# A change to a kernel

A Trainium2 kernel in raw Bass. Each change is traced through the code before it is run; then its result is given, and at the end why.

## The inputs

From the reference program:

~~~python
D_MODEL = 1024
BATCH = 1
SEQ = 512
DEPTH = 1
EPS = 1e-6
A_GROUPS = 8
A_GROUP_DIM = D_MODEL // A_GROUPS
A_WIDTH = A_GROUPS * A_GROUP_DIM
CHUNK = 128
B_HEADS = 8
B_HEAD_DIM = D_MODEL // 16
B_V_DIM = 2 * B_HEAD_DIM
QK_WIDTH = B_HEADS * 2 * B_HEAD_DIM
B_WIDTH = B_HEADS * B_V_DIM
Q_BLOCK = 128
IN_COLS = 2 * A_WIDTH + 2 * QK_WIDTH + B_WIDTH
N_GROUPS = 4
EXPERTS_PER_GROUP = 8
N_EXPERTS = N_GROUPS * EXPERTS_PER_GROUP
TOP_K = 2
D_EXPERT = D_MODEL // 4
MOE_BLOCK = 128
MEM_LEN = 256
HEAD_DIM = 64
NSA_HEADS = 8
NSA_GROUPS = 2
NSA_HPG = NSA_HEADS // NSA_GROUPS
NSA_WIDTH = NSA_HEADS * HEAD_DIM
KV_WIDTH = NSA_GROUPS * HEAD_DIM
CMP_BLOCK = 32
CMP_STRIDE = 16
CMP_HIDDEN = 256
SLC_BLOCK = 64
SLC_TOPK = 16
WINDOW = 512
NSA_Q_BLOCK = 64
FORCE = 1e6
CONV_WIDTH = 512
CONV_KSIZE = 31
MEM_HEADS = 4
MEM_HEAD_DIM = 128
MEM_WIDTH = MEM_HEADS * MEM_HEAD_DIM
N_BRANCH = 3
D_FF = -(-8 * D_MODEL // (3 * 256)) * 256
RMS_EPS = 1e-6
LN_EPS = 1e-5
def setup_inputs(seed=0):
    out = dict(first_inputs(seed))
    for name, value in second_inputs(seed + 1).items():
        if name != "x":
            out[name + "_2"] = value
    return out
def setup_inputs(seed=0):
    import zlib
    import numpy as np
    out = dict(_drawn_inputs(seed))
    spreads = {}
    factors = {'v_norm_g': 3.743,
     'b_s': 2.961,
     'q_norm_g': 4.238,
     'k_norm_g': 2.86,
     'lambda_k1': 5.195,
     'lambda_q2': 5.584,
     'sub_norm_g': 3.944,
     'b_gate': 3.786,
     'b_rg': 5.837,
     'b_re': 4.757,
     'norm_mix_2': 8.0,
     'nsa_qk_norm_2': 8.0,
     'cmp_pos_2': 46.296,
     'conv_b_2': 47.61,
     'conv_ln_g_2': 40.009,
     'conv_ln_b_2': 198.599,
     'norm_mem_2': 8.0,
     'mem_qk_norm_2': 8.0,
     'norm_ffn_2': 14.405}
    for name, (base, spread) in spreads.items():
        noise = np.random.default_rng([zlib.crc32(name.encode()), seed]).standard_normal(out[name].shape)
        drawn = base * np.exp(spread * noise) if base else spread * noise
        out[name] = __import__('jax').numpy.asarray(drawn.astype(out[name].dtype))
    for name, factor in factors.items():
        out[name] = (out[name] * factor).astype(out[name].dtype)
    return out
~~~

## The kernel

This version passes the check below. Parts that the changes do not touch are left out, as marked.

~~~python
from contextlib import ExitStack
import numpy as np
import concourse.bass as bass
from concourse import mybir
ALU = mybir.AluOpType
ACT = mybir.ActivationFunctionType
F32 = mybir.dt.float32
AX = mybir.AxisListType.X
P = 128
D = 1024
T = 512
KD = D // P
NT = T // P
HEADS1 = 8
EXPERTS, GROUPS, EPG, DFE = 32, 4, 8, 256
FE = DFE // P
MEM = 256
NCMP = T // 16 - 1
CMPF = 2
LP = 16
CONVT = 4
# ... lines 22 to 42 left out
C0 = {}
NCHUNK = 0
for _name, _n in COUNTS:
    C0[_name] = NCHUNK
    NCHUNK += _n
MOE0, MOE1 = C0["moe"], C0["moe"] + EXPERTS * CPE
CMP0, CMP1 = C0["cmp"], C0["cmp"] + 8
# ... lines 50 to 90 left out
def block_program(nc, xT, memT, stream, small, rows, outT, cT_dram, x_dram, gates_dram, tok_dram):
    with ExitStack() as ctx:
# ... lines 93 to 96 left out
        psum = ctx.enter_context(nc.psum_tensor("psum", [P, 8, 512], F32))
# ... lines 98 to 110 left out
        ones = sb("ones", [P, P])
# ... lines 112 to 117 left out
        root = sb("root", [P, 2, 512])
        eps = sb("eps", [P, 2])
# ... lines 120 to 133 left out
        csq = sb("csq", [64, 64])
        ztmp = area[:, 54, :]
        loads = [sem(f"ring{i}") for i in range(R)]
        weights_used = sem("weights_used")
        w_hi, w_lo = sem("w_hi"), sem("w_lo")
        x_in, params_in, mem_in = sem("x_in"), sem("params_in"), sem("mem_in")
# ... lines 140 to 182 left out
        before = row[:, 256:384]
# ... lines 184 to 186 left out
        for part in ("sq", "sum", "root", "out"):
            st["norm" + part] = sem(f"norm_{part}")
# ... lines 189 to 194 left out
        S = lambda name: st[name]
        HB = {"qk": 0, "kv": 16, "q2": 18, "km": 26}
        NB = {"n1": 0, "nx": 1, "nm": 2, "nf": 3}
# ... lines 198 to 215 left out
        def q2_entries():
            return ([(C0["q2"] + j, (HH, HL), T, Q2 + j, kgs[:, 1:2], ones64, 1.0 / 64) for j in range(4)]
                    + [(C0["q2"] + 4 + j, (HH, HL), T, QM + j, kgs[:, 2:3], ones, 1.0 / P) for j in range(4)])
        km_tiles = area[:, KM:KM + 2, :].rearrange("p a (b n) -> p (a b) n", n=MEM)
        mem_tiles = area[:, MEMT:MEMT + 4, :].rearrange("p a (b n) -> p (a b) n", n=MEM)
        def mem_part(base, k):
            return tr(base + k // 2)[:, MEM * (k % 2):MEM * (k % 2) + MEM]
        mem_sq = area[:, SCR2:SCR2 + 4, :].rearrange("p a (b n) -> p (a b) n", n=MEM)
# ... lines 224 to 254 left out
        TURNED = {"diff": (1,), "mem": (0,)}
        PRE = {"diff": "d", "nsa": "n", "mem": "m"}
# ... lines 257 to 269 left out
        def _(sp):
# ... lines 271 to 288 left out
            for c in range(R, R + PLAIN):
                sp.wait_ge(weights_used, c - R + 1)
# ... lines 291 to 294 left out
            sp.wait_ge(weights_used, MOE0)
# ... lines 296 to 299 left out
            with sp.Fori(0, (MOE1 - MOE0) // RM - 1) as t:
                for i in range(R):
                    sp.wait_ge(weights_used, t * RM + (MOE0 + i + 1))
                    load(t * RM + (MOE0 + RM + i), (MOE0 + i) % R)
                for x in range(3):
                    sp.wait_ge(weights_used, t * RM + (MOE0 + R + 2 * x + 2))
                    load_two(t * RM + (MOE0 + RM + R + 2 * x), x)
            for c in range(MOE1, MOE1 + R):
                sp.wait_ge(weights_used, c - RM + 1)
# ... lines 309 to 313 left out
        def _(pool):
# ... lines 315 to 422 left out
            pool.wait_ge(S("conv_u"), CONVT)
# ... lines 424 to 442 left out
        def _(pe):
            def wait_chunk(c):
                pe.wait_ge(w_lo, split_no(c) + 1)
            def mm(out, lhsT, rhs, first, last):
                return nc.tensor.matmul(out, lhsT, rhs, start=first, stop=last)
# ... lines 448 to 453 left out
            def by_tile(c, bank, rhs, n=T, off=0, nk=KD, used=True):
# ... lines 455 to 457 left out
                if used:
                    ins.then_inc(weights_used, 1)
# ... lines 460 to 470 left out
            def norm_sum(name, sq, n=T, bank=7):
                for k in range(KD):
                    pe.wait_ge(S("normsq"), KD * NB[name] + k + 1)
                    ins = mm(psum[:, bank, 0:n], ones[:], sq(k), k == 0, k == KD - 1)
                ins.then_inc(S("normsum"), 1)
            def token_major(c, banks, lhs, nt, ready):
                for kp in range(4):
# ... lines 478 to 485 left out
                    ins.then_inc(weights_used, 1)
            def normed(name, entries, lag=2, prior=None):
                n_e, b0 = len(entries), HB[name]
                for j in range(n_e + lag):
                    if j < n_e:
                        c, base, n, _, _, _, _ = entries[j]
                        if j >= 4:
                            pe.wait_ge(S("hdout"), b0 + j - 3)
                        elif prior is not None:
                            prior(j)
                        by_tile(c, j % 4, rhs_of(base), n)
                    if j >= lag:
                        jj = j - lag
                        n, mat = entries[jj][2], entries[jj][5]
                        pe.wait_ge(S("hdsq"), b0 + jj + 1)
                        if jj >= 2:
                            pe.wait_ge(S("hdroot"), b0 + jj - 1)
                        mm(psum[:, 4 + jj % 2, 0:n], mat[:], area[:, (SCR if name == "qk" else SCR2) + jj % 2, 0:n],
                           True, True).then_inc(
                            S("hdsum"), 1)
            def attention(kind, fill=None):
                units, maps = score_items(kind)
                a, nm, nt = PRE[kind], len(maps), len(TURNED[kind])
# ... lines 509 to 552 left out
            def waited(hi, lo, ready, base, do):
                def of(k):
                    if do:
                        pe.wait_ge(ready, base + k + 1)
# ... lines 557 to 566 left out
            ins.then_inc(S("normsum"), 1)
            spread_rstd(1)
            for kp in range(PLAIN):
# ... lines 570 to 576 left out
                ins.then_inc(weights_used, 1)
            for kp in range(PLAIN, 4):
# ... lines 579 to 585 left out
                ins.then_inc(weights_used, 1)
# ... lines 587 to 609 left out
            def gate1(u):
# ... lines 611 to 618 left out
                if half:
                    ins.then_inc(weights_used, 1)
            attention("diff", fill=gate1)
            def spread(lo, hi):
                for h in range(lo, hi):
                    if h >= 4:
                        pe.wait_ge(S("on_norm"), h - 3)
                    mm(psum[:, 4 + h % 4, :], area[0:8, PT + 2 + h // 4, P * (h % 4):P * (h % 4) + P],
                       root[0:8, 0, :], True, True).then_inc(S("on_bc"), 1)
            pe.wait_ge(S("ya_split"), 8)
            for m in range(KD):
# ... lines 630 to 638 left out
                elif m >= 4:
# ... lines 640 to 654 left out
            for m in range(2):
                k = KD - 1
                mm3(psum[:, m, :], parts(C0["out1"] + m, P * k, P * k + P), (tr(MGH + k), tr(MGL + k)), False,
                    True).then_inc(weights_used, 1)
# ... lines 659 to 663 left out
            def x1_sums(k, last):
                for t in range(NT):
                    ins = mm(psum[:, 7, 256 + t:257 + t], tile(SQ1 + k)[:, P * t:P * t + P], ones[:, 0:1], False,
# ... lines 667 to 691 left out
            for n in range(6):
                mm(psum[:, 4, :], ones[:], dist[:].bitcast(F32), True, True)
# ... lines 694 to 697 left out
            for j in range(NT - 1):
                n = NT - 1 - j
                ins = mm(psum[:, 5, 32 + 32 * j:128].rearrange("p (i e) -> p i e", i=n), ones[:],
                         M[:, j:j + 1, :].to_broadcast([P, n, EXPERTS]), False, j == NT - 2)
            ins.then_inc(S("pos_mm"), 1)
            for j in range(NT):
                ins = mm(psum[:, 6, 0:32], ones[:], M[:, j, :], j == 0, j == NT - 1)
            ins.then_inc(S("pos_mm"), 1)
            def turn_sel(g, p, bank):
                for i in range(NT):
                    ins = nc.tensor.transpose(psum[:, bank, P * i:P * i + P],
                                              sel[:, i, P * p:P * p + P].bitcast(F32), ident[:])
                ins.then_inc(S("sp_t"), 1)
            def weigh(g, p, bank, at, first=0):
                for i in range(NT):
                    ins = mm(psum[:, bank, at + first:at + WCOL], sel[:, i, P * p:P * p + P].bitcast(F32),
# ... lines 714 to 718 left out
            def gathered():
# ... lines 720 to 722 left out
                def turn_rows(g, p, half):
# ... lines 724 to 726 left out
                    elif p or g == 1:
# ... lines 728 to 733 left out
                def scatter(g, half, m):
# ... lines 735 to 739 left out
                    elif g or half or m >= 2:
# ... lines 741 to 746 left out
                def opening(n):
# ... lines 748 to 755 left out
                    elif n == 3:
# ... lines 757 to 761 left out
                    elif n == 5:
# ... lines 763 to 767 left out
                    elif 6 <= n < 10:
# ... lines 769 to 773 left out
                    elif n == 10 or n == 11:
# ... lines 775 to 777 left out
                def unit(g, n):
# ... lines 779 to 781 left out
                    elif n < 4:
# ... lines 783 to 791 left out
                    elif n < 8:
# ... lines 793 to 798 left out
                    elif n < 12:
# ... lines 800 to 802 left out
                    elif n < 16:
                        scatter(g, 0, 2 * n - 24)
                        scatter(g, 0, 2 * n - 23)
                def between(g, p, step):
                    if p == 0 and step in (1, 4, 7):
                        unit(g, step // 3)
                    elif p and step in (1, 4, 7, 10):
                        unit(g, 4 * p - 1 + step // 3)
                def first(g, p, kps):
                    for kp in kps:
                        w = [chunk(g, GC["h", p] + 2 * kp + ex) for ex in range(2)]
                        for k in (2 * kp, 2 * kp + 1):
                            if k == 0 or k == 4:
                                pe.wait_ge(S("sp_gd" if k else "sp_ga"), PAIRS * g + p + 1)
                            for ex in range(2):
# ... lines 818 to 821 left out
                                if k == 2 * kp + 1:
                                    ins.then_inc(weights_used, 1)
                            between(g, p, k)
                def turn(g, p):
                    pe.wait_ge(S("sp_hid"), g * PAIRS + p + 1)
                    for f in range(FE):
                        ins = nc.tensor.transpose(psum[:, 2, P * f:P * f + P],
                                                  root[:, 0, 256 * (p % 2) + P * f:256 * (p % 2) + P * f + P],
                                                  ident[:])
                    ins.then_inc(S("sp_T"), 1)
                def second(g, p):
# ... lines 833 to 837 left out
                    for f in range(FE):
                        w = [chunk(g, GC["w", p] + 2 * f + ex) for ex in range(2)]
                        for half in range(2):
                            for ex in range(2):
# ... lines 842 to 844 left out
                                if half:
                                    ins.then_inc(weights_used, 1)
# ... lines 847 to 863 left out
            def dense():
# ... lines 865 to 867 left out
                mm(psum[:, 5, :], ones[:], tile(SQ1), True, False)
                mm(psum[:, 5, :], ones[:], tile(SQ1 + KD - 1), False, True).then_inc(S("fb_sum"), 1)
# ... lines 870 to 874 left out
                with pe.Fori(0, GROUPS) as g:
                    for step, p in SEQ:
                        if step == "h":
                            pe.wait_ge(S("fb_hid"), g * (EPG * FE) + (2 * FE * p + 1))
                            pe.wait_ge(S("fb_add"), g * (PAIRS * KD) + (KD * max(p - 1, 0) + 1))
                            for kp in range(4):
                                for ex in range(2):
# ... lines 882 to 889 left out
                                    ins.then_inc(weights_used, 1)
                        else:
                            pe.wait_ge(S("fb_hid"), g * (EPG * FE) + (2 * FE * min(p + 2, PAIRS) + 1))
                            w2s = {}
                            for m in range(KD):
                                pe.wait_ge(S("fb_add"), g * (PAIRS * KD) + max(KD * p + m - 4 + 2, 1))
                                for x in range(4):
# ... lines 897 to 902 left out
                                    if m == KD - 1:
                                        ins.then_inc(weights_used, 1)
# ... lines 905 to 920 left out
            for k in range(KD):
                pe.wait_ge(S("normsq"), KD * NB["nx"] + k + 1)
                ins = token_sums(tile(Q2 + k), k, k == KD - 1)
            ins.then_inc(S("normsum"), 1)
            spread_rstd(2)
            for kp in range(2):
                c = C0["vsw"] + kp
                wait_chunk(c)
                for t in range(NT):
                    for kk in range(4):
                        k = 4 * kp + kk
                        if t == 0:
                            pe.wait_ge(S("normout"), KD * NB["nx"] + k + 1)
                        ins = mm3(psum[:, t, 0:256], tokens(HH, HL)(k, t), parts(c, 256 * kk, 256 * kk + 256),
                                  k == 0, k == KD - 1)
                ins.then_inc(weights_used, 1)
# ... lines 937 to 944 left out
            normed("kv", kv_entries())
            for j in range(2):
                by_tile(C0["kv2"] + 2 + j, 2 + j, rhs_of((HH, HL)))
            pe.wait_ge(S("hdout"), HB["kv"] + 2)
            for c in range(CONVT):
                if c >= 2:
                    pe.wait_ge(S("conv_u"), c - 1)
                for w in range(2):
                    by_tile(C0["conv"] + 2 * c + w, 4 + 2 * (c % 2) + w, rhs_of((HH, HL)))
            pe.wait_ge(S("kv_raw"), 2)
            cw2 = sml[:, S0["cw2"][0]:S0["cw2"][1]].rearrange("p (k f n) -> p k f n", k=2, f=CMPF)
            for kv in range(2):
                pe.wait_ge(S("kv_xp"), 4 * kv + 4)
                for q in range(4):
                    c = CMP0 + 4 * kv + q
                    pe.wait_ge(loads[c % R], 16 * landed(c))
                    for l in range(4):
                        for f in range(CMPF):
                            ins = mm(psum[:, 2 * kv + f, 0:2 * NCMP],
                                     ring[:, c % R, 256 * l + P * f:256 * l + P * f + P],
                                     xp_raw[kv][:, 2 * NCMP * (4 * q + l):2 * NCMP * (4 * q + l + 1)],
# ... lines 966 to 971 stand in the diff
            for g in range(2):
                for f in range(CMPF):
# ... lines 974 to 985 stand in the diff
                c = C0["vm"] + kp
                wait_chunk(c)
                for t in range(2):
                    for kk in range(2):
                        k = 2 * kp + kk
                        ins = mm3(psum[:, 6 + t, :], tuple(mem_part(b, k)[:, P * t:P * t + P] for b in (MEMH, MEML)),
                                  parts(c, 512 * kk, 512 * kk + 512), k == 0, k == KD - 1)
                ins.then_inc(weights_used, 1)
            pe.wait_ge(S("hdout"), HB["km"] + 4)
            pe.wait_ge(S("vm_out"), 2)
            def gate2(n, ks):
                c = C0["gate2"] + n
                if 0 in ks:
                    wait_chunk(c)
                    if n:
                        pe.wait_ge(S("gate_raw"), 2 * KD + n)
                for k in ks:
                    ins = mm3(psum[:, 7, :], parts(c, P * k, P * k + P), (tr(HH + k), tr(HL + k)), k == 0, k == KD - 1)
                if KD - 1 in ks:
                    ins.then_inc(weights_used, 1)
            def nsa_scores(u):
# ... lines 1007 to 1025 left out
            def nsa_turn(u, x):
# ... lines 1027 to 1034 left out
                else:
                    ins = nc.tensor.transpose(psum[0:NCMP, 4 + x % 2, 0:P], nsa_cprob(u)[:, x - 4, :], ident[:])
# ... lines 1037 to 1071 left out
            for c in range(CONVT):
                ins = mm(psum[:, 6, :], ones[:], tile(CV + c), c == 0, c == CONVT - 1)
            ins.then_inc(S("ln_sum"), 1)
            def branch(p, e):
# ... lines 1076 to 1084 left out
                ins = by_tile(c, n % 8, lambda k: (tr(src[0][k]), tr(src[1][k])), off=off, nk=4, used=False)
                if merge_freed(p, m, br):
                    ins.then_inc(weights_used, 1)
# ... lines 1088 to 1092 left out
            for c in range(CONVT):
                pe.wait_ge(S("ln_sq"), c + 1)
                ins = mm(psum[:, 7, :], ones[:], tile(SCR2 + c), c == 0, c == CONVT - 1)
# ... lines 1096 to 1115 left out
            for m in range(2):
                k = KD - 1
                mm3(psum[:, m, :], parts(C0["out2"] + m, P * k, P * k + P), (tr(MGH2[k]), tr(GATES2[1][k])), False,
                    True).then_inc(weights_used, 1)
# ... lines 1120 to 1124 left out
            token_sums(tile(SCR2), 0, True).then_inc(S("normsum"), 1)
            spread_rstd(3)
            for half in range(2):
                if half:
                    pe.wait_ge(S("xf_out"), KD)
                else:
                    for e in range(3):
                        wait_chunk(C0["ffn0"] + e)
                    for k in range(KD):
                        pe.wait_ge(S("normout"), KD * NB["nf"] + k + 1)
                        for e in range(3):
                            ins = mm3(psum[:, e, :], parts(C0["ffn0"] + e, P * k, P * k + P), (tr(FFH + k), tr(FFL + k)),
                                      k == 0, k == KD - 1)
                            if k == KD - 1:
                                ins.then_inc(weights_used, 1)
# ... lines 1140 to 1145 left out
                for f in range(FH):
# ... lines 1147 to 1155 left out
                    if f < FH - 1:
                        ins.then_inc(weights_used, 1)
                    elif half == 0:
                        pe.wait_ge(S("xf_out"), KD)
                        pe.sem_inc(weights_used, 1)
        @block.scalar
        def _(act):
            def A(out, in_, f, bias=0.0, scale=1.0, accum=None):
                if accum is not None:
                    return nc.scalar.activation(out, in_, f, bias=bias, scale=scale, accum_out=accum)
                return nc.scalar.activation(out, in_, f, bias=bias, scale=scale)
            used = [0]
            def high(c):
                act.wait_ge(loads[c % R], 16 * landed(c))
                A(ring_hi[:, c % RS, :], ring[:, c % R, :], ACT.Copy).then_inc(w_hi, 1)
            def follow(n):
                for q in range(used[0] + 1, n + 1):
                    act.wait_ge(weights_used, q)
                    c = q - 1 + RS
                    if c < MOE0 or MOE1 <= c < CMP0 or CMP1 <= c < NCHUNK:
                        high(c)
                used[0] = max(used[0], n)
            def norm(name, src, sq, n=T, ready=None, bank=7, then=None):
                for k in range(KD):
                    if ready is not None:
                        ready(k)
                    A(sq(k), src(k), ACT.Square).then_inc(S("normsq"), 1)
                if then is not None:
                    then()
                act.wait_ge(S("normsum"), NB[name] + 1)
                if n == T and name != "n2":
                    A(root[:, 1, 0:NT], psum[:, 0:NT, 0], ACT.Sqrt, bias=eps[:, 0:1], scale=1.0 / D).then_inc(
                        S("normroot"), 1)
                    return
                A(root[:, 0, 0:n], psum[:, bank, 0:n], ACT.Sqrt, bias=eps[:, 0:1], scale=1.0 / D).then_inc(
                    S("normroot"), 1)
            def normed(name, entries, lag=1):
                b0 = HB[name]
                for j in range(len(entries) + lag):
                    if j < len(entries):
                        c, _, n, _, _, _, _ = entries[j]
                        follow(c + 1)
                        if j >= 2:
                            act.wait_ge(S("hdsum"), b0 + j - 1)
                        A(tile((SCR if name == "qk" else SCR2) + j % 2, n), psum[:, j % 4, 0:n], ACT.Square).then_inc(S("hdsq"), 1)
                    if j >= lag:
                        jj = j - lag
                        n, inv = entries[jj][2], entries[jj][6]
                        act.wait_ge(S("hdsum"), b0 + jj + 1)
                        if jj >= 2:
                            act.wait_ge(S("hdout"), b0 + jj - 1)
                        A(root[:, jj % 2, 0:n], psum[:, 4 + jj % 2, 0:n], ACT.Sqrt, bias=eps[:, 0:1],
                          scale=inv).then_inc(S("hdroot"), 1)
            def attention(kind, fill=None):
                units, maps = score_items(kind)
                a, nm, nt = PRE[kind], len(maps), len(TURNED[kind])
                for u in range(len(units) + 3):
                    if fill is not None:
                        fill(u)
                    if u < len(units):
                        h, i = units[u]
                        for mi, m in enumerate(maps):
                            t = u * nm + mi
                            n = att_map(kind, h, i, m)[2]
                            act.wait_ge(S(a + "nm"), t + 1)
                            if t >= 6 and kind == "diff":
                                act.wait_ge(S("dt"), (t - 6) // 2 + 1)
                            elif t >= SLOTS_P[kind] and kind == "mem":
# ... lines 1224 to 1241 left out
            A(flag[0:1, 1:2], eps[0:1, 0:1], ACT.Sqrt)
            norm("n1", lambda k: tile(X0 + k), lambda k: tile(SCR + k),
                 ready=lambda k: act.wait_ge(S("x_rest") if k else x_in, 8 * KD) if k % 4 == 0 else None)
            act.sem_inc(w_hi, PLAIN)
            for c in range(PLAIN, RS):
                high(c)
            act.wait_ge(S("n1_pair"), 6)
            for hf in range(2):
                follow(C0["va"] + 4 * hf + 4)
                for t in range(NT):
                    if hf:
                        act.wait_ge(S("va_ss"), t + 1)
                    A(tile(SCR + t), psum[:, 4 * hf + t, :], ACT.Square).then_inc(S("va_sq"), 1)
                act.wait_ge(S("va_ss"), 4 * hf + 4)
                A(vss[:, 4 * hf:4 * hf + 4, :], vss[:, 4 * hf:4 * hf + 4, :], ACT.Sqrt, eps[:, 0:1], 1.0 / P).then_inc(
                    S("va_root"), 1)
            for j in range(8):
                follow(C0["u"] + j + 1)
                A(tile(U + j), psum[:, j % 4, :], ACT.Copy).then_inc(S("u_out"), 1)
            vb = flat(VB, NT * D).rearrange("p (t n) -> p t n", t=NT)
            for hf in range(2):
                follow(C0["vb"] + 4 * hf + 4)
                for t in range(NT):
                    A(vb[:, t, 512 * hf:512 * hf + 512], psum[:, 4 * hf + t, :], ACT.Copy).then_inc(S("v_out"), 1)
            normed("qk", qk_entries())
            act.wait_ge(S("lam_e"), 5)
            A(lamt[:, 2:4], lamt[:, 0:2], ACT.Exp).then_inc(S("lam_e"), 1)
            def gate1(u):
                if u % 2 == 0 and 2 <= u <= 4 * KD:
                    n = u // 2 - 1
                    act.wait_ge(weights_used, C0["gate1"] + n + 1)
# ... lines 1273 to 1275 left out
                    follow(C0["gate1"] + n + 1)
                elif u % 2 and 3 <= u:
# ... lines 1278 to 1282 left out
            for j in range(8):
                act.wait_ge(S("dov"), j + 1)
                A(tile(ONSQ[j]), tile(Q + j), ACT.Square).then_inc(S("onsq"), 1)
# ... lines 1286 to 1290 left out
            follow(C0["merge1"] + 1)
            act.wait_ge(S("onsum"), 8)
            A(root[0:8, 0, :], psum[0:8, 6, :], ACT.Sqrt, eps[0:8, 0:1], 1.0 / P).then_inc(S("onroot"), 1)
            act.wait_ge(S("gates_in0"), 16 * 2 * KD)
            for j in range(2):
                for m in range(KD):
                    t = tile((GA1, GB1)[j] + m)
                    A(t, t, ACT.Sigmoid, par("bgate", 8 * j + m)).then_inc(S("g1_act"), 1)
                    follow(C0["merge1"] + KD * j + m + 1)
# ... lines 1300 to 1304 left out
            def after_out1(k):
                follow(C0["out1"] + k + 1)
                act.wait_ge(S("x_added"), k + 1)
            def preload(f, at):
                A(flag[0:1, at:at + 1], eps[0:1, 0:1], f)
# ... lines 1310 to 1318 left out
            for m in range(KD - 1):
                after_out1(m)
                A(tile(SQ1 + m), tile(X + m), ACT.Square).then_inc(S("x1_sq"), 1)
# ... lines 1322 to 1324 left out
            preload(ACT.Sqrt, 2)
            after_out1(KD - 1)
            A(tile(SQ1 + KD - 1), tile(X + KD - 1), ACT.Square).then_inc(S("x1_sq"), 1)
            x1_rows(KD - 2)
            act.wait_ge(S("lg_mm"), 1)
            A(rs[:, 8, :], psum[:, 7, 256:260], ACT.Sqrt, eps[:, 0:1], 1.0 / D).then_inc(S("rt_root"), 1)
# ... lines 1331 to 1337 left out
            def turned_sel(g, p, bank):
                act.wait_ge(S("sp_t"), g * PAIRS + p + 1)
                A(selT[g % 2][:, p, :], psum[:, bank, :], ACT.Copy).then_inc(S("sp_selT"), 1)
            def gathered():
# ... lines 1342 to 1345 left out
                def silu(g, p):
                    act.wait_ge(weights_used, g * CPG + (C0["moe"] + GC["h", p] + 8))
# ... lines 1348 to 1351 left out
                    A(root[:, 0, 256 * (p % 2):256 * (p % 2) + 256], psum[:, p % 2, 0:256], ACT.Silu, 0.0,
                      rsl[g % 2][:, p:p + 1]).then_inc(S("sp_silu"), 1)
                def high(g, p):
                    act.wait_ge(weights_used, g * CPG + (C0["moe"] + GC["w", p] + 4))
                    A(yt_hi[:, p, :].rearrange("p (a b) -> p a b", a=2), psum[:, 3:5, :], ACT.Copy).then_inc(
                        S("sp_yh"), 1)
# ... lines 1358 to 1364 left out
                high(0, 0)
# ... lines 1366 to 1371 left out
                high(0, 1)
# ... lines 1373 to 1375 left out
                high(0, 2)
                high(0, 3)
                for g in range(1, GROUPS):
# ... lines 1379 to 1386 left out
                    high(g, 0)
# ... lines 1388 to 1394 left out
                    high(g, 1)
# ... lines 1396 to 1398 left out
                    high(g, 2)
                    high(g, 3)
            def dense():
                act.wait_ge(S("fb_sum"), 1)
                A(root[:, 0, :], psum[:, 5, :], ACT.Sqrt, bias=eps[:, 0:1], scale=1.0 / D).then_inc(S("fb_root"), 1)
                with act.Fori(0, GROUPS) as g:
                    for n in range(EPG):
                        for f in range(FE):
                            act.wait_ge(weights_used, g * CPG + (C0["moe"] + GC["h", n // 2] + 7 + n % 2))
                            act.wait_ge(S("fb_hid"), g * (EPG * FE) + (max(FE * n + f - 1, 0) + 1))
                            A(root[:, f, :], psum[:, 4 * (n % 2) + 2 * f, :], ACT.Silu).then_inc(S("fb_silu"), 1)
# ... lines 1410 to 1415 left out
            used[0] = MOE1
            def loads2():
                for c in range(RS):
                    high(MOE1 + c)
            norm("nx", lambda k: tile(X + k), lambda k: tile(Q2 + k), then=loads2,
                 ready=lambda k: act.wait_ge(S("sp_x"), KD * (2 * GROUPS - 1) + k + 1))
            for k in range(KD):
                act.dma_start(x_dram[k], tile(X + k)).then_inc(S("stored"), 16)
            follow(C0["vsw"] + 2)
            for t in range(NT):
                A(vsw[:, t, :], psum[:, t, 0:256], ACT.Copy).then_inc(S("vsw_out"), 1)
            act.wait_ge(S("gn_mm"), 1)
            A(gn[:].rearrange("p t n -> p (t n)"), psum[:, 4, 0:96], ACT.Sigmoid).then_inc(S("gn_act"), 1)
            for k in range(KD):
                act.dma_start(mem_tiles[:, k, :], memT[k]).then_inc(mem_in, 16)
            normed("kv", kv_entries())
            for j in range(2):
                follow(C0["kv2"] + 3 + j)
                A(tile(KVC + j), psum[:, 2 + j, :], ACT.Copy).then_inc(S("kv_raw"), 1)
            act.wait_ge(S("kv_raw"), 2)
            for j in range(2):
                src = tile(KVC + j).rearrange("p (n two) -> p two n", two=2)
                for g in range(2):
                    for par_ in range(2):
                        A(x2[64 * par_:64 * par_ + 64, j, g, :], src[64 * g:64 * g + 64, par_, :], ACT.Copy).then_inc(
                            S("kv_x2"), 1)
            for c in range(CONVT):
                follow(C0["conv"] + 2 * c + 2)
# ... lines 1444 to 1465 stand in the diff
            normed("km", km_entries())
            follow(C0["vm"] + 4)
            for t in range(2):
                A(tile(VM + t), psum[:, 6 + t, :], ACT.Copy).then_inc(S("vm_out"), 1)
            act.wait_ge(S("hdsum"), HB["km"] + 4)
            def gate2_out(n):
                act.wait_ge(weights_used, C0["gate2"] + n + 1)
                if n >= 2:
                    act.wait_ge(S(f"gate_kept{n % 2}"), 16 * (KD + n // 2))
                A(root[:, n % 2, :], psum[:, 7, :], ACT.Copy).then_inc(S("gate_raw"), 1)
                follow(C0["gate2"] + n + 1)
            def gate2_keep(n):
                act.wait_ge(S("gate_raw"), 2 * KD + n + 1)
                act.dma_start(gates_dram[2 * KD + n], root[:, n % 2, :]).then_inc(S(f"gate_kept{n % 2}"), 16)
            def nsa_turned(u, x):
                act.wait_ge(S("nt"), 6 * u + x + 1)
                if x == 0 and u:
                    act.wait_ge(S("no"), u)
                n = P * (NSA_UNITS[u][1] + 1)
                if x < 4:
                    A(tile(PT2 + x, n), psum[:, 4 + x % 2, 0:n], ACT.Copy).then_inc(S("npt"), 1)
                else:
                    A(nsa_cpt(x - 4), psum[0:NCMP, 4 + x % 2, 0:P], ACT.Copy).then_inc(S("npt"), 1)
# ... lines 1489 to 1513 left out
            def gate2_mem(u):
# ... lines 1515 to 1517 left out
                elif u % 2 and 3 <= u:
# ... lines 1519 to 1529 left out
            for c in range(CONVT):
                act.wait_ge(S("ln_d"), c + 1)
                A(tile(SCR2 + c), tile(CV + c), ACT.Square).then_inc(S("ln_sq"), 1)
            act.wait_ge(S("ln_sum"), 2)
            A(root[:, 0, :], psum[:, 7, :], ACT.Sqrt, eps[:, 1:2], 1.0 / (CONVT * P)).then_inc(S("ln_root"), 1)
            for c in range(CONVT):
# ... lines 1536 to 1544 left out
            for p in range(4):
                if p < 3:
                    sigmoids(p + 1)
                follow(C0["merge2"] + 3 * p + 3)
# ... lines 1549 to 1555 left out
            def after_out2(k):
                follow(C0["out2"] + k + 1)
                act.wait_ge(S("x_added"), KD + k + 1)
            norm("nf", lambda k: tile(X3 + k), lambda k: tile(SCR2 + k), ready=after_out2)
            for half in range(2):
                for f in range(FH):
                    follow(C0[f"ffn{half}"] + 2 * f + 1)
# ... lines 1563 to 1565 left out
                follow(C0[f"down{half}"] + FH - 1)
# ... lines 1567 to 1571 left out
        def _(dve):
# ... lines 1573 to 1583 left out
            def norm(name, src, raw, hi, lo, gain, n=T, bc=0):
                dve.wait_ge(S("normroot"), NB[name] + 1)
                if bc:
                    V.reciprocal(root[:, 1, 0:NT], root[:, 1, 0:NT]).then_inc(S("rstd_ok"), 1)
                    dve.wait_ge(S("rstd_bc"), bc)
                else:
                    link(V.reciprocal(root[:, 0, 0:n], root[:, 0, 0:n]))
                for k in range(KD):
                    ins = V.scalar_tensor_tensor(out=raw(k), in0=src(k), scalar=par(gain, k),
                                                 in1=psum[:, 7, :] if bc else root[:, 0, 0:n],
                                                 op0=ALU.mult, op1=ALU.mult)
                    if hi is not None:
                        link(ins)
                        ins = split(hi(k), lo(k), raw(k))
                    ins.then_inc(S("normout"), 1)
            def add_square(name, sq, k):
                dve.wait_ge(S("normsq"), KD * NB[name] + k + 1)
# ... lines 1601 to 1604 left out
            def normed(name, entries, dst, between=None):
                for j, (c, _, n, to, gain, _, _) in enumerate(entries):
                    dve.wait_ge(S("hdroot"), HB[name] + j + 1)
                    r = root[:, j % 2, 0:n]
                    link(V.reciprocal(r, r))
                    V.scalar_tensor_tensor(out=dst(j, to), in0=psum[:, j % 4, 0:n], scalar=gain, in1=r,
                                           op0=ALU.mult, op1=ALU.mult).then_inc(S("hdout"), 1)
                    if between is not None:
                        between(j)
# ... lines 1614 to 1625 left out
            def attention(kind, between=None):
                units, maps = score_items(kind)
                a, nm, nt = PRE[kind], len(maps), len(TURNED[kind])
                for u in range(len(units) + 1):
                    if u < len(units):
                        h, i = units[u]
                        for mi, m in enumerate(maps):
                            t = u * nm + mi
                            n = att_map(kind, h, i, m)[2]
                            dve.wait_ge(S(a + "s"), t + 1)
                            V.tensor_reduce(negm[:, t % 16:t % 16 + 1], psum[:, t % 4, 0:n], AX, ALU.max,
                                            negate=True).then_inc(S(a + "nm"), 1)
                    if u >= 1:
                        h, i = units[u - 1]
                        for mi, m in enumerate(maps):
                            t = (u - 1) * nm + mi
# ... lines 1642 to 1647 left out
                            elif kind == "diff":
# ... lines 1649 to 1661 left out
            def nsa_cmaxima(u):
                i, col, p = NSA_UNITS[u][1], 8 * (u % 2), nsa_cprob(u)
                dve.wait_ge(S("ns"), 4 * u + 4)
                link(V.tensor_tensor(p, psum[:, 0:2, 0:NCMP],
                                     cmpneg[:, i, :].unsqueeze(1).to_broadcast([P, 2, NCMP]), ALU.add))
# ... lines 1667 to 1676 left out
            def nsa_cscaled(u):
# ... lines 1678 to 1680 left out
                link(V.tensor_tensor(p, p, cmp01[:, i, :].unsqueeze(1).to_broadcast([P, 2, NCMP]), ALU.mult))
# ... lines 1682 to 1697 left out
            for k in range(0, KD, 2):
                dve.wait_ge(S("normsq"), k + 2)
                V.tensor_tensor(tile(SCR + k), tile(SCR + k), tile(SCR + k + 1), ALU.add).then_inc(S("n1_pair"), 1)
            dve.wait_ge(S("normroot"), 1)
            V.reciprocal(root[:, 1, 0:NT], root[:, 1, 0:NT]).then_inc(S("rstd_ok"), 1)
# ... lines 1703 to 1724 left out
            va = flat(VA, NT * D).rearrange("p (t n) -> p t n", t=NT)
# ... lines 1726 to 1746 left out
            normed("qk", qk_entries(), lambda j, to: tile(to))
# ... lines 1748 to 1752 left out
            V.reciprocal(root[0:8, 0, :], root[0:8, 0, :]).then_inc(S("on_rec"), 1)
            def gated(j, m):
                t = tile((GA1, GB1)[j] + m)
                dve.wait_ge(S("g1_act"), KD * j + m + 1)
                dve.wait_ge(weights_used, C0["merge1"] + KD * j + m + 1)
# ... lines 1758 to 1779 left out
            for m in range(KD):
                if m >= 3:
                    add_sq1(m - 2)
                dve.wait_ge(weights_used, C0["out1"] + m + 1)
# ... lines 1784 to 1963 left out
            def dense():
                dve.wait_ge(S("fb_root"), 1)
                V.reciprocal(root[:, 0, :], root[:, 0, :]).then_inc(S("fb_root"), 1)
# ... lines 1967 to 1974 left out
                with dve.Fori(0, GROUPS) as g:
                    dve.wait_ge(S("cb_in"), g * (16 * EPG) + 16 * EPG)
                    for step, p in SEQ:
                        if step == "h":
                            for n in (2 * p, 2 * p + 1):
                                for f in range(FE):
                                    q = FE * n + f + 1
                                    dve.wait_ge(S("fb_silu"), g * (EPG * FE) + q)
                                    V.tensor_tensor(root[:, f, :], root[:, f, :], tile(CBT + n), ALU.mult).then_inc(
# ... lines 1984 to 1987 left out
                        else:
                            for m in range(KD):
                                if m < KD - 1:
                                    dve.wait_ge(S("fb_y"), g * (PAIRS * (KD - 1)) + ((KD - 1) * p + m + 1))
                                else:
                                    dve.wait_ge(weights_used, g * CPG + (C0["moe"] + GC[step, p] + 4))
# ... lines 1994 to 2006 left out
            normed("kv", kv_entries(), lambda j, to: tile(to))
# ... lines 2008 to 2010 left out
            for kv in range(2):
                dve.wait_ge(S("kv_x2"), 4 * kv + 4)
# ... lines 2013 to 2019 left out
            for c in range(CONVT):
                dve.wait_ge(S("conv_sig"), c + 1)
                V.tensor_tensor(upad[:, c, TAPS - 1:TAPS - 1 + T], tile(SCR2 + c % 2), psum[:, 4 + 2 * (c % 2), :],
                                ALU.mult).then_inc(S("conv_u"), 1)
            dve.wait_ge(S("conv_u"), CONVT)
# ... lines 2025 to 2027 left out
            for g in range(2):
                s = slice(NCMP * g, NCMP * g + NCMP)
                V.scalar_tensor_tensor(out=kc[64 * g:64 * g + 64, 0:NCMP], in0=psum[0:64, 4, s],
                                       scalar=par("nsag", 1)[0:64, :], in1=root[0:64, 0, s],
                                       op0=ALU.mult, op1=ALU.mult).then_inc(S("cmp_out"), 1)
            norm("nm", lambda k: mem_tiles[:, k, :], lambda k: mem_tiles[:, k, :], lambda k: mem_part(MEMH, k),
                 lambda k: mem_part(MEML, k), "normmem", MEM)
            normed("q2", q2_entries(), lambda j, to: tile(to), between=lambda j: conv_taps(22 + j, 23 + j))
# ... lines 2036 to 2054 left out
            dve.wait_ge(S("ln_sq"), CONVT)
            for c in range(CONVT):
                V.tensor_tensor(tile(CV + c), tile(CV + c), root[:, 0, :], ALU.mult).then_inc(S("ln_n"), 1)
# ... lines 2058 to 2061 left out
            for p in range(4):
                done = {0: 0, 1: 0}
                for e, (m, br) in enumerate(merge_order(p)):
# ... lines 2065 to 2068 left out
                    if merge_freed(p, m, br):
                        dve.wait_ge(weights_used, C0["merge2"] + merge_freed(p, m, br))
# ... lines 2071 to 2081 left out
            for m in range(KD):
                if m >= 2:
                    add_square("nf", SCR2, m - 1)
                dve.wait_ge(weights_used, C0["out2"] + m + 1)
# ... lines 2086 to 2089 left out
            for half in range(2):
                for f in range(FH):
                    dve.wait_ge(S("ff_silu"), FH * half + f + 1)
                    dve.wait_ge(weights_used, C0[f"ffn{half}"] + 2 * f + 2)
# ... lines 2094 to 2106 left out
def layout(a):
# ... lines 2108 to 2112 left out
    kv = w2in[:, 512:1280]
# ... lines 2114 to 2170 left out
~~~

## The check

Each version is built for the chip and then run in the instruction-level simulator with its race detector on. The run must end, and the outputs must be finite and agree with the reference within bounds. A version can fail by a data race, a semaphore race, a deadlock, NaN or inf, wrong values, a read of memory that it has not written, or a refusal by the build. The simulator fills memory that was never written with NaN and refuses most reads of bytes that still belong to an earlier tile.

## Change 1, to the kernel above

~~~diff
--- before.py
+++ after.py
@@ -966,6 +966,7 @@
                                      q == 0 and l == 0, q == 3 and l == 3)
                     ins.then_inc(weights_used, 1)
             pe.wait_ge(S("conv_u"), CONVT)
+            norm_sum("nm", lambda k: mem_sq[:, k, :], MEM, 7)
             pe.wait_ge(S("cmp_gelu"), 4)
             for f in range(CMPF):
                 ins = mm(psum[0:64, 4, 0:2 * NCMP], cw2[:, 0, f, :], gh[:, 0, f, :], f == 0, f == CMPF - 1)
@@ -974,12 +975,14 @@
                     ins = mm(psum[0:NCMP, 5, 64 * g:64 * g + 64], gh[:, 1, f, NCMP * g:NCMP * g + NCMP],
                              cw2[:, 1, f, :], f == 0, f == CMPF - 1)
             ins.then_inc(S("cmp_mm"), 1)
-            pe.wait_ge(S("cmp_out"), 2)
-            mm(psum[0:64, 6, 0:2 * NCMP], ones[0:64, 0:64], csq[:, 0:2 * NCMP], True, True).then_inc(S("cmp_mm"), 1)
-            pe.wait_ge(S("cmp_out"), 4)
-            norm_sum("nm", lambda k: mem_sq[:, k, :], MEM, 0)
-            pe.wait_ge(S("normroot"), NB["nm"] + 1)
-            normed("q2", q2_entries())
+            def cmp_sums(j):
+                if j == 1:
+                    pe.wait_ge(S("cmp_out"), 2)
+                    mm(psum[0:64, 6, 0:2 * NCMP], ones[0:64, 0:64], csq[:, 0:2 * NCMP], True, True).then_inc(
+                        S("cmp_mm"), 1)
+                elif j == 2:
+                    pe.wait_ge(S("cmp_out"), 4)
+            normed("q2", q2_entries(), prior=cmp_sums)
             pe.wait_ge(S("normout"), KD * NB["nm"] + 8)
             normed("km", km_entries(), prior=lambda j: pe.wait_ge(S("hdout"), HB["q2"] + 5 + j))
             for kp in range(4):
@@ -1444,22 +1447,31 @@
                 if c >= 2:
                     act.wait_ge(S("conv_u"), c - 1)
                 A(tile(SCR2 + c % 2), psum[:, 5 + 2 * (c % 2), :], ACT.Sigmoid).then_inc(S("conv_sig"), 1)
+            act.wait_ge(mem_in, 16 * KD)
+            act.wait_ge(S("conv_u"), CONVT)
+            for k in range(KD):
+                A(mem_sq[:, k, :], mem_tiles[:, k, :], ACT.Square).then_inc(S("normsq"), 1)
             for kv in range(2):
-                follow(C0["cmp"] + 4 * kv + 4)
+                act.wait_ge(weights_used, C0["cmp"] + 4 * kv + 4)
                 for f in range(CMPF):
                     A(gh[:, kv, f, :], psum[:, 2 * kv + f, 0:2 * NCMP], ACT.Gelu_apprx_tanh).then_inc(S("cmp_gelu"), 1)
+                if kv == 0:
+                    high(CMP1)
+                    high(CMP1 + 1)
             act.wait_ge(S("cmp_mm"), 1)
             A(csq[:, 0:2 * NCMP], psum[0:64, 4, 0:2 * NCMP], ACT.Square).then_inc(S("cmp_out"), 1)
             for g in range(2):
                 if g == 0:
                     A(vc[0:NCMP, :, :], psum[0:NCMP, 5, 0:128].rearrange("p (g n) -> p g n", g=2), ACT.Copy).then_inc(
                         S("cmp_out"), 1)
+            used[0] = C0["cmp"] + 6
+            follow(C0["cmp"] + 8)
             act.wait_ge(S("cmp_mm"), 2)
             A(root[0:64, 0, 0:2 * NCMP], psum[0:64, 6, 0:2 * NCMP], ACT.Sqrt, eps[0:64, 0:1], 1.0 / 64).then_inc(
                 S("cmp_root"), 1)
             act.wait_ge(S("cmp_out"), 4)
-            norm("nm", lambda k: mem_tiles[:, k, :], lambda k: mem_sq[:, k, :], MEM,
-                 ready=lambda k: act.wait_ge(mem_in, 16 * KD) if k == 0 else None, bank=0)
+            act.wait_ge(S("normsum"), NB["nm"] + 1)
+            A(root[:, 0, 0:MEM], psum[:, 7, 0:MEM], ACT.Sqrt, bias=eps[:, 0:1], scale=1.0 / D).then_inc(S("normroot"), 1)
             act.wait_ge(S("normout"), KD * NB["nm"] + 8)
             normed("q2", q2_entries())
             act.wait_ge(S("hdout"), HB["q2"] + 8)
~~~

### Trace

1. The hunks, in order.
 - PE hunk one adds `norm_sum("nm", lambda k: mem_sq[:, k, :], MEM, 7)` after the `conv_u` wait. It touches bank 7, `normsq` and `normsum`.
 - PE hunk two drops the old bank-0 `norm_sum` and the `normroot` wait. The csq sum (bank 6) and the two `cmp_out` waits move into `cmp_sums`, passed as `prior` to `normed("q2", ...)`.
 - The ACT hunk moves the eight squares into `mem_sq` (area SCR2 to SCR2+3) ahead of the gelus. It replaces `follow` there by a plain wait, adds `high(CMP1)` and `high(CMP1 + 1)`, then sets `used[0]` and calls `follow`. The nm Sqrt now reads bank 7.

2. Operands. `norm_sum(name, sq, n=T, bank=7)` receives n=256 and bank=7. Each matmul writes `psum[:, 7, 0:256]`, 1 KiB of a 2 KiB bank, with `start` at k=0 and `stop` at k=7. The Square is an SBUF-to-SBUF activation of [128, 256]. `prior(j)` takes one argument, and so does `cmp_sums(j)`. All operands are legal.

3. Is bank 7 free when the new sum starts? Conv trips c=1 and c=3 write banks 6 and 7. ACT reads `5 + 2 * (c % 2)` = 7 and raises `conv_sig`; DVE waits `conv_sig` at c+1, reads bank 6 and raises `conv_u`. PE's `pe.wait_ge(S("conv_u"), CONVT)` with CONVT=4 stands before the new line, so the sigmoid of c=3 is done. The next printed PE writer of bank 7 is vm, after `pe.wait_ge(S("normout"), KD * NB["nm"] + 8)`. That value follows DVE's wait on `normroot`, which the Sqrt reading bank 7 raises.

4. Are the squares ready and correctly counted? `NB["nm"]` is 2, so PE waits for 17 at k=0, 21 at k=4 and 24 at k=7. n1 and nx gave 8 each, and the new loop gives 17 to 24. Each Square completes before its increment, and the eight follow `act.wait_ge(mem_in, 16 * KD)`, which is 128, the full count of the eight DMAs ACT issued earlier. `normsum` becomes 3 and ACT waits `NB["nm"] + 1` = 3.

5. Does the earlier write of `mem_sq` hit live data? `tile(SCR2 + c % 2)` holds the sigmoids, read by DVE up to `conv_u` = 4. The added `act.wait_ge(S("conv_u"), CONVT)` covers both slots. The kv normed squares in the same slots were consumed before conv. For SCR2+2 and SCR2+3 the printed lines show no user in this window. The addresses of `xp_raw`, `x2` and `gh` are left out, so an alias there cannot be excluded, nor does a printed line suggest one. On the far side, ACT next writes SCR2 in `normed("q2")` after `normout` 24, which comes after `normsum` and so after PE's reads.

6. Can the squares block the gelus in a cycle? `conv_u` needs DVE and `conv_sig`; ACT issued all four sigmoids before it waits. The PE cmp loops wait for `loads` and `kv_xp`, and `kv_xp` comes from DVE work on `kv_x2`, produced before conv. No ACT gelu is needed until `cmp_gelu` 4. PE therefore brings `weights_used` to cmp+8 without later ACT work.

7. Does the chunk bookkeeping agree? `follow` maps q to chunk q-1+RS. Skipping q = cmp+5 and cmp+6 through `used[0] = C0["cmp"] + 6` skips chunks cmp+4+RS and cmp+5+RS. These equal CMP1 and CMP1+1 (cmp+8, cmp+9) exactly when RS is 4. Then q = cmp+1 to cmp+4 gave only cmp chunks, which `follow` does not split, and the remaining `follow(C0["cmp"] + 8)` splits cmp+10 and cmp+11. RS stands in a left-out line. With RS=4 the sequence of splits is unchanged: cmp+8, 9, 10, 11. With another RS, a chunk would be skipped or doubled; no printed line shows such a value.

8. Is the `ring_hi` slot free for `high(CMP1)`? At RS=4 its earlier occupants cmp+4 and cmp+0 are never split, so the last PE reader was a conv chunk. ACT has already waited `weights_used` at cmp+4, past all of conv. `high` itself waits for the chunk's load; SP's load waits on PE's count, which step 6 shows reaches cmp+8. The second call closes the same way. The code that makes `w_lo` is left out; it sees the same order of `w_hi`.

9. The q2 loop on PE. Trip j=0: `prior(0)` does nothing and `by_tile` writes bank 0. Banks 0 to 3 held the cmp products; `pe.wait_ge(S("cmp_gelu"), 4)` orders every gelu read first, so the dropped `normroot` wait is not needed for bank 0, which nm no longer uses. Trip j=1: `cmp_out` 2, then bank 6, then bank 1. Trip j=2: `cmp_out` 4, bank 2, then the jj=0 sum into bank 4. Trip j=3 writes bank 3 and bank 5. From j=4 the `hdout` waits apply as before.

10. Are banks 4 and 5 free at j=2? The four `cmp_out` increments are the csq Square (reads bank 4), the vc copy (bank 5) and two DVE kc products (bank 4). `prior(2)` runs before the sum in that trip, so the order holds. Can `cmp_out` 2 be met by other increments? The DVE products read `root`, which ACT fills only after `cmp_mm` 2, and PE raises that after the wait. DVE's lines between `conv_u` and the products are left out, though they were not changed.

11. Deadlock walk with q2 open. PE at j=0 needs the split of CMP1, issued by ACT before the kv=1 gelus. PE then raises `cmp_mm` 2 at j=1 after two ACT increments that need only `cmp_mm` 1. ACT's `follow(C0["cmp"] + 8)` before `cmp_mm` 2 needs counts already reached and loads already allowed. Then come `cmp_root`, DVE, `cmp_out` 4, Sqrt on bank 7, `normroot`, `normout`, and q2 squares. PE at j=2 needs cmp+10, split before that, and `hdsq` 19, which follows. No cycle appears.

12. The `root` buffer. The nm Sqrt overwrites `root[:, 0, 0:256]` after `act.wait_ge(S("cmp_out"), 4)`, when DVE has read the cmp factors. The q2 Sqrts come after `normout` 24. Nothing was loosened here.

13. Weighing. No printed line gives a failure. The riskiest new access is the early write of `mem_sq` into SCR2, closed for its two known slots by `act.wait_ge(S("conv_u"), CONVT)`. The remaining doubt is an unseen alias in SCR2+2 and SCR2+3, and RS being other than 4. The forecast is that the version should pass.

Verdict before the run: it passes the check (chance of passing: 80 in 100).

### Result

The version passed the check. It also gave the right result on a Trainium2 chip.

## Why change 1 passed

A near version deadlocked:

~~~text
DeadlockException: Deadlock detected!
simulate(): machine quiescent with 65 timeline(s) still parked — deadlock:
  core 0 I-1037: parked on SemWait { wait: SyncWait { sync_type: semaphore, id: 107, ant_name: Some("w_hi"), wait_mode: sem_ge_imm, wait_value: Some(95), wait_reg: None }, receive_overhead_ns: 35 }
  core 0 I-12343: parked on SemWait { wait: SyncWait { sync_type: semaphore, id: 222, ant_name: Some("cmp_mm"), wait_mode: sem_ge_imm, wait_value: Some(2), wait_reg: None }, receive_overhead_ns: 8 }
[cut]
~~~

From that version to this one:

~~~diff
--- before.py
+++ after.py
@@ -1456,4 +1456,7 @@
                 for f in range(CMPF):
                     A(gh[:, kv, f, :], psum[:, 2 * kv + f, 0:2 * NCMP], ACT.Gelu_apprx_tanh).then_inc(S("cmp_gelu"), 1)
+                if kv == 0:
+                    high(CMP1)
+                    high(CMP1 + 1)
             act.wait_ge(S("cmp_mm"), 1)
             A(csq[:, 0:2 * NCMP], psum[0:64, 4, 0:2 * NCMP], ACT.Square).then_inc(S("cmp_out"), 1)
@@ -1462,8 +1465,9 @@
                     A(vc[0:NCMP, :, :], psum[0:NCMP, 5, 0:128].rearrange("p (g n) -> p g n", g=2), ACT.Copy).then_inc(
                         S("cmp_out"), 1)
+            used[0] = C0["cmp"] + 6
+            follow(C0["cmp"] + 8)
             act.wait_ge(S("cmp_mm"), 2)
             A(root[0:64, 0, 0:2 * NCMP], psum[0:64, 6, 0:2 * NCMP], ACT.Sqrt, eps[0:64, 0:1], 1.0 / 64).then_inc(
                 S("cmp_root"), 1)
-            follow(C0["cmp"] + 8)
             act.wait_ge(S("cmp_out"), 4)
             act.wait_ge(S("normsum"), NB["nm"] + 1)
~~~

The easiest break was a cycle between the q2 projections and the compression tail. With `prior=cmp_sums`, `normed` runs `by_tile` for j=0 first and only at j=1 issues the csq matmul that raises `cmp_mm` to 2. So the first q2 chunk must be split before ACT may wait for `cmp_mm` 2.

`if kv == 0:` with `high(CMP1)` keeps this right: the split is issued before the kv=1 gelus and before `act.wait_ge(S("cmp_mm"), 2)`. `follow(C0["cmp"] + 8)` now stands before that wait as well.

The near version had its only printed split of these chunks, `follow(C0["cmp"] + 8)`, after that wait and the Sqrt raising `cmp_root`. Its message shows I-12343 parked on `cmp_mm` 2, likely ACT, and I-1037 parked on `w_hi` 95, likely the engine that makes the low half. PE then lacks the j=0 chunk and never reaches the csq matmul.

The rule comes from the code: `pe.wait_ge(w_lo, split_no(c) + 1)` stands in `wait_chunk`. That `w_lo` follows `w_hi`, and that q2 begins at `CMP1`, are left-out lines; the message fits both. `used[0] = C0["cmp"] + 6` keeps the two early splits from being repeated, if RS is 4.

The trace in hindsight. The forecast was right. Step 11 decided it: PE at j=0 needs the split of `CMP1`, and ACT issues it before waiting for `cmp_mm` 2. That is the cycle the near version closed.

The recounts hold: `normsq` 17 to 24, `normsum` 3, `cmp_out` 4, `hdsq` 18+1=19, and splits cmp+8, 9, 10, 11 at RS=4.

Step 7 rested on RS, step 8 on the chunk order and the making of `w_lo`, step 11 on q2 starting at `CMP1`; all are left out. Step 5 left the addresses of `xp_raw`, `x2` and `gh` open. The pass reports no race there in the simulator; the separate chip run gave the right result. Both fit RS=4. Step 13 ranked the SCR2 write as riskiest, above this cycle.

To carry over. When a matmul that raises a semaphore is moved behind a projection on PE, check that the weight split for that projection is issued on its engine before that engine waits for the semaphore, and that split bookkeeping neither skips nor repeats a chunk.
